# A change to a kernel

A Trainium2 kernel in raw Bass. Each change is traced through the code before it is run; then its result is given, and at the end why.

## The inputs

From the reference program:

~~~python
D_MODEL = 1024
BATCH = 1
SEQ = 256
DEPTH = 1
GROUP_HEADS = 4
HEAD_DIM = 64
GROUP_WIDTH = GROUP_HEADS * HEAD_DIM
N_GROUPS = 4
D_MIX = N_GROUPS * GROUP_WIDTH
IN_SIZES = (GROUP_WIDTH, GROUP_WIDTH, GROUP_WIDTH, GROUP_WIDTH, GROUP_HEADS, GROUP_HEADS, GROUP_WIDTH, GROUP_WIDTH, GROUP_WIDTH, GROUP_WIDTH, GROUP_WIDTH, GROUP_WIDTH, GROUP_WIDTH, GROUP_WIDTH, GROUP_WIDTH, GROUP_WIDTH)
N_IN = sum(IN_SIZES)
MLSTM_F_OFFSET = 4 * GROUP_WIDTH + GROUP_HEADS
MLSTM_CHUNK = 64
HGRN_CHUNK = 64
SCONV_WIDTH = 3
MOBA_BLOCK = 256
MOBA_TOPK = 3
MOBA_QCHUNK = 32
REL_BUCKETS = 32
REL_MAX_DIST = 128
N_MEM = 256
CROSS_HEADS = 4
CROSS_HEAD_DIM = 128
CROSS_WIDTH = CROSS_HEADS * CROSS_HEAD_DIM
D_FF = 2816
FFN_CONV_WIDTH = 3
RMS_EPS = 1e-6
NEG_BIG = -1e30
FOX_HEADS = 8
NSA_HEADS = 8
NSA_GROUPS = 2
NSA_HPG = NSA_HEADS // NSA_GROUPS
BRANCH_WIDTH = 512
N_BRANCH = 2
N_NSA_BRANCH = 3
ROPE_DIM = HEAD_DIM // 4
ROPE_THETA = 500000.0
Q_BLOCK = 128
CMP_LEN = 32
def setup_inputs(seed=0):
    out = dict(first_inputs(seed))
    for name, value in second_inputs(seed + 1).items():
        if name != "x":
            out[name + "_2"] = value
    return out
def setup_inputs(seed=0):
    import zlib
    import numpy as np
    out = dict(_drawn_inputs(seed))
    spreads = {}
    factors = {'mlstm_norm': 3.443,
     'hgrn_norm': 3.324,
     'ffn_conv_b': 8.0,
     'norm_mix_2': 8.0,
     'fox_f_bias_2': 64.0,
     'nsa_cmp_pos_2': 8.0,
     'norm_ffn_2': 8.0,
     'peer_u_2': 2.932,
     'norm_final_2': 8.122}
    for name, (base, spread) in spreads.items():
        noise = np.random.default_rng([zlib.crc32(name.encode()), seed]).standard_normal(out[name].shape)
        drawn = base * np.exp(spread * noise) if base else spread * noise
        out[name] = jnp.asarray(drawn.astype(out[name].dtype))
    for name, factor in factors.items():
        out[name] = (out[name] * factor).astype(out[name].dtype)
    return out
~~~

## The kernel

This version passes the check below. Parts that the changes do not touch are left out, as marked.

~~~python
from contextlib import ExitStack
import numpy as np
import concourse.bass as bass
from concourse import mybir
P = 128
T = 256
NT = T // P
DM = 1024
KC = DM // P
PC = 1024
NR = 4
NB = 4
HD = 64
# ... lines 14 to 108 left out
def jobs():
    out = []
    n = {}
    def job(name, sem):
        n[sem] = n.get(sem, 0) + 1
        out.append((name, sem, n[sem]))
# ... lines 115 to 204 left out
JOBS = jobs()
JOB = {name: n for n, (name, _, _) in enumerate(JOBS)}
def build(nc, a):
    with ExitStack() as ctx:
        sems = {}
        def S(name):
            if name not in sems:
                sems[name] = ctx.enter_context(nc.semaphore(name))
            return sems[name]
        BASE = -(-nc.sbuf_base // 32) * 32
        def sb(name, at, n, dt=F32):
# ... lines 216 to 220 left out
        at = 160 + wide
# ... lines 222 to 227 left out
        XH = sb("XH", at, KC * T, F32R).rearrange("p (c t) -> p c t", c=KC)
        XL = sb("XL", at + KC * T, KC * T, F32R).rearrange("p (c t) -> p c t", c=KC)
        at += 2 * KC * T
# ... lines 231 to 237 left out
        acc = ctx.enter_context(nc.psum_tensor("acc", [P, NT, 2, 512], F32))[:]
        accf = acc.rearrange("p t n c -> p t (n c)")
# ... lines 240 to 252 left out
        def C(name, lo=0, n=1):
            at, _ = COLS[name]
            return cols[:, at + lo:at + lo + n]
        ident = K("ident")
        pl = Place(0)
        x = pl.take(NT * DM).rearrange("p (t d) -> p t d", t=NT)
        const = pl.take(NCONST - 256)
        xn = pl.take(NT * DM).rearrange("p (t d) -> p t d", t=NT)
        tmp = pl.take(DM)
        gain = pl.take(DM)
        att = pl.take(3 * 1024)
        attS, attP, attT = (att[:, k * 1024:(k + 1) * 1024].rearrange("p (b n) -> p b n", b=2) for k in range(3))
        squared = att[:, 0:DM]
# ... lines 266 to 292 left out
        memr = area[:, pl.at - NT * DM:pl.at].rearrange("p (t d) -> p t d", t=NT)
        pad = pl.take(2 * 258).rearrange("p (k t) -> p k t", k=2)
        oc = hgD
        relv = gain[:, 0:512]
# ... lines 297 to 324 left out
        mg = pl.take(NT * 2 * DM).rearrange("p (t b n) -> p t b n", t=NT, b=2)
# ... lines 326 to 349 left out
        xkeep = nc.dram_tensor("xkeep", [P, NT * DM], F32).ap()
        ahead = nc.dram_tensor("ahead", [AHEAD, P, T], F32).ap()
        ss, rms_x, rms, rstd = small[:, 0:4], small[:, 4:6], small[:, 6:8], small[:, 8:10]
# ... lines 353 to 361 left out
        bank_ready = [S(f"bank{b}_ready") for b in range(NB)]
        def got(eng, name):
            n = JOB[name]
            eng.wait_ge(bank_ready[n % NB], n // NB + 1)
            return ring[:, n % NB, :]
        def stepper(eng, chain):
            counts = {}
            def link(ins, name=chain):
                counts[name] = counts.get(name, 0) + 1
                ins.then_inc(S(name), 1)
                eng.wait_ge(S(name), counts[name])
# ... lines 373 to 401 left out
        def _(pe):
            mm = nc.tensor.matmul
            def bank(name):
                n = JOB[name]
                if n >= NB:
                    _, sem, value = JOBS[n - NB]
                    pe.wait_ge(S(sem), value)
                return ring[:, n % NB, :]
            def done(ins, name):
                ins.then_inc(bank_ready[JOB[name] % NB], 1)
# ... lines 412 to 414 left out
                ins.then_inc(S("pe_fence"), 1)
                pe.wait_ge(S("pe_fence"), fences[0])
            def piece(key, k):
                q = 2 * SLOT_AT[key] + k
                pe.wait_ge(S("lo_ready"), q + 1)
                return q, q % NR
            def mm3(out, w, x, first, last, q=0):
                ins = mm(out, w[0], x[0], start=first, stop=False)
                if q > 0:
                    ins.then_inc(S("piece_free"), 1)
                mm(out, w[0], x[1], start=False, stop=False)
                return mm(out, w[1], x[0], start=False, stop=last)
            def part(b, f):
# ... lines 428 to 455 stand in the diff
                for c in range(KC):
                    ins = mm3(b[:, 1, :], part(r, lambda z: z[:, c * P:(c + 1) * P]), (XH[:, c, :], XL[:, c, :]),
                              c == 0, c == KC - 1, q if c == 0 else 0)
                done(ins, name)
            def proj_T(name, key):
                b = bank(name).rearrange("p (k t) -> p k t", k=2)
                for k in range(2):
                    q, r = piece(key, k)
                    for c in range(KC):
                        ins = mm3(b[:, k, :], part(r, lambda z: z[:, c * P:(c + 1) * P]), (XH[:, c, :], XL[:, c, :]),
                                  c == 0, c == KC - 1, q if c == 0 else 0)
                done(ins, name)
            def proj_R(name, key):
                b = bank(name).rearrange("p (t n) -> p t n", t=2)
                (q0, r0), (q1, r1_) = piece(key, 0), piece(key, 1)
                for t in range(NT):
                    tok = slice(t * P, (t + 1) * P)
                    for c in range(KC):
                        k = c % 4
                        q = q0 if (t, c) == (0, 0) else q1 if (t, c) == (1, 4) else 0
                        ins = mm3(b[:, t, :], (XH[:, c, tok], XL[:, c, tok]),
                                  part(r0 if c < 4 else r1_, lambda z: z[:, k * 256:(k + 1) * 256]),
                                  c == 0, c == KC - 1, q)
                done(ins, name)
            def proj_acc(use, keys, src):
                last = 2 * len(keys) - 1
                def products(c, q, r, t, free):
                    for n in range(2):
                        tok = slice(t * P, (t + 1) * P)
                        ins = mm3(acc[:, t, n, :], (src[0][:, c, tok], src[1][:, c, tok]),
# ... lines 486 to 488 left out
                for i, key in enumerate(keys[:-1]):
                    if use == 3:
                        pe.wait_ge(S("ffn_hidden"), 2 * i + 2)
                    for k in range(2):
                        q, r = piece(key, k)
                        for t in range(NT):
                            if i == k == 0 and use > 1:
                                pe.wait_ge(S("acc_free"), NT * (use - 2) + t + 1)
                            products(2 * i + k, q, r, t, t == 0)
                if use == 3:
                    pe.wait_ge(S("ffn_hidden"), FC)
                held = [piece(keys[-1], k) for k in range(2)]
                for t in range(NT):
                    for k, (q, r) in enumerate(held):
                        ins = products(last - 1 + k, q, r, t, t == k)
                    ins.then_inc(S("acc_ready"), 1)
            def merge_half(j, t):
# ... lines 506 to 508 left out
                tok = slice(t * P, (t + 1) * P)
                (q0, r0), (q1, r1_) = piece(("merge", j), 0), piece(("merge", j), 1)
                for c in range(KC):
                    k = c % 4
                    q = q0 if (t, c) == (0, 0) else q1 if (t, c) == (1, 4) else 0
                    ins = mm3(b, (XH[:, c, tok], XL[:, c, tok]),
                              part(r0 if c < 4 else r1_, lambda z: z[:, k * 256:(k + 1) * 256]),
                              c == 0, c == KC - 1, q)
                if t:
                    ins.then_inc(S("merge_done"), 1)
            def gate_T(out, w, lo, n):
                for c in range(KC):
                    ins = mm3(out, (w[0][:, c, lo:lo + n], w[1][:, c, lo:lo + n]), (XH[:, c, :], XL[:, c, :]),
                              c == 0, c == KC - 1)
                return ins
            def rows_to_T(name, src, c0, n=2):
                b = bank(name).rearrange("p (c t) -> p c t", c=2)
                for ci in range(n):
                    for t in range(NT):
                        ins = nc.tensor.transpose(b[:, ci, t * P:(t + 1) * P],
                                                  src[:, t, (c0 + ci) * P:(c0 + ci + 1) * P], ident)
                done(ins, name)
            def score(u):
# ... lines 532 to 535 left out
                b = bank(("score", u))
                tok = slice(t * P, (t + 1) * P)
                for i in EVEN_ODD[len(heads)]:
# ... lines 539 to 542 left out
                    r = slice((h % 2) * HD, (h % 2) * HD + HD)
# ... lines 544 to 549 left out
                    else:
                        g, hp = h // 4, h % 4
                        r = slice(g * HD, g * HD + HD)
# ... lines 553 to 557 left out
                done(ins, ("score", u))
            def turn(u):
                kind, t, heads, n = UNITS[u]
                b = bank(("turn", u))
                pe.wait_ge(S("att_exp"), u + 1)
                k = min(n, P)
                for i in range(len(heads) * n // k):
                    ins = nc.tensor.transpose(b[0:k, i * P:(i + 1) * P], attP[:, u % 2, i * k:(i + 1) * k], ident)
                done(ins, ("turn", u))
            def pv(u):
                kind, t, heads, n = UNITS[u]
                b = bank(("pv", u))
# ... lines 570 to 590 left out
                done(ins, ("pv", u))
# ... lines 592 to 616 left out
            def level(lv):
                pe.wait_ge(S("hg_x"), lv + 1)
                for t in range(NT):
                    b = bank(("hG", lv, t))
                    for h in EVEN_ODD[4]:
                        if h == 1:
                            fence(ins)
                        r = slice((h % 2) * HD, (h % 2) * HD + HD)
# ... lines 625 to 630 left out
                    done(ins, ("hG", lv, t))
            ML = [(0, [0, 1], slice(0, T)), (0, [2, 3], slice(0, T)), (1, [0, 1, 2, 3], slice(P, T))]
            def mlstm_unit(u):
                s, heads, tok = ML[u]
                n = tok.stop - tok.start
                b = bank(("mD", u))
                for i, h in enumerate(heads):
                    ins = mm(b[:, i * n:(i + 1) * n], sel4[0:4, h, :], gi[0:4, 6, tok], start=True, stop=True)
                done(ins, ("mD", u))
                b = bank(("mQK", u))
                for i in EVEN_ODD[len(heads)]:
# ... lines 642 to 644 left out
                    r = slice((h % 2) * HD, (h % 2) * HD + HD)
                    ins = mm(b[:, i * n:(i + 1) * n], TT["mk"][r, h // 2, s * P:(s + 1) * P], TT["mq"][r, h // 2, tok],
                             start=True, stop=True)
                done(ins, ("mQK", u))
            input_slot(0)
            pe.wait_ge(S("gw_split"), 1)
            gw1 = tuple(z[:, 0:64].rearrange("p (c n) -> p c n", c=KC) for z in (gwh, gwl))
            b = bank(("gate",)).rearrange("p (k t) -> p k t", k=2)
            for k in range(2):
                ins = gate_T(b[0:4, k, :], gw1, 4 * k, 4)
            done(ins, ("gate",))
            input_slot(1)
            pe.wait_ge(S("rel_ready"), 1)
            done(mm(bank(("bias",))[0:4, :], C("rel", 0, 4)[0:33], K("oh")[0:33], start=True, stop=True), ("bias",))
# ... lines 659 to 712 left out
            for i in Y_ORDER:
                src, sem, v = ((hm, "hn_done", 1), (ya, "att_out", len(ATT1)), (ho, "hn_done", 2))[i]
                pe.wait_ge(S(sem), v)
# ... lines 716 to 736 left out
            for i, key in enumerate(T2):
# ... lines 738 to 741 left out
                if i == 0:
                    gw2 = tuple(z[:, 64:320].rearrange("p (c n) -> p c n", c=KC) for z in (gwh, gwl))
                    done(gate_T(bank(("gate2",))[0:32, 0:T], gw2, 0, 32), ("gate2",))
                if i == 1:
                    pe.wait_ge(S("gate2_copied"), 1)
                    b = bank(("ngT",))
                    for t in range(NT):
                        ins = nc.tensor.transpose(b[:, 32 * t:32 * t + 32], gates2[0:32, t * P:(t + 1) * P], ident[0:32, 0:32])
                    done(ins, ("ngT",))
# ... lines 751 to 756 left out
            for i in range(3):
                b = bank(("rope", i)).rearrange("p (k t) -> p k t", k=2)
                for k in range(2):
                    ins = mm(b[:, k, :], K("rot"), t2[:, 2 * i + k, :], start=True, stop=True)
                done(ins, ("rope", i))
            pe.wait_ge(S("kw_split"), 1)
            b = bank(("crow",))[0:2 * NCMP].rearrange("p (j s n) -> p j s n", j=2, s=2)
# ... lines 764 to 773 left out
            done(ins, ("crow",))
            pe.wait_ge(S("acc_free"), NT * 3)
            merge_half(0, 0)
            pe.wait_ge(S("crow_copied"), 1)
            b = bank(("chid",))
            for j in range(2):
                for s in range(2):
                    ins = mm(b[:, 32 * j:32 * j + 30], crow[:, j, s], ident[0:30, 0:30], start=s == 0, stop=s == 1)
            done(ins, ("chid",))
            merge_half(0, 1)
            pe.wait_ge(S("chid_done"), 1)
            done(mm(bank(("ck2",))[:, 0:30], C("w2k", 0, 128), chid[:, 0, 0:30], start=True, stop=True), ("ck2",))
            def compressed_keys():
                pe.wait_ge(S("ck2_done"), 1)
                done(mm(bank(("crot",))[:, 0:30], K("rot"), ckc[:, 0, 0:30], start=True, stop=True), ("crot",))
                b = bank(("cv2",))
                for g in range(2):
                    ins = mm(b[0:NCMP, g * HD:(g + 1) * HD], chid[:, 1, g * NCMP:(g + 1) * NCMP], C("w2v", 0, 64),
                             start=True, stop=True)
                done(ins, ("cv2",))
# ... lines 794 to 802 left out
            proj_acc(5, [("branch", i) for i in range(2, 4)], (XH[:, 4:8], XL[:, 4:8]))
            for t in range(NT):
                pe.wait_ge(S("merged"), t + 1)
                for h in range(2):
                    b = bank(("mT", 2 * t + h))
                    for i in range(4):
                        c = 4 * h + i
                        ins = nc.tensor.transpose(b[:, i * P:(i + 1) * P], mg[:, t, 0, c * P:(c + 1) * P], ident)
                    done(ins, ("mT", 2 * t + h))
# ... lines 812 to 819 left out
            for t in range(NT):
                for q in range(4):
                    b = bank(("ps", t, q))
# ... lines 823 to 825 left out
                    done(ins, ("ps", t, q))
            pe.wait_ge(S("acc_free"), NT * 6)
            def hidden_ahead(n, k, chunks=range(KC)):
# ... lines 829 to 833 left out
                for c in chunks:
                    w = part(r, lambda z: z[:, c * P:(c + 1) * P])
                    ins = mm(o, w[0], XH[:, c, :], start=c == 0, stop=False)
                    if c == 0:
                        ins.then_inc(S("piece_free"), 1)
                    mm(o, w[0], XL[:, c, :], start=False, stop=False)
                    ins = mm(o, w[1], XH[:, c, :], start=False, stop=c == KC - 1)
                if chunks[-1] == KC - 1:
                    ins.then_inc(S("early_hidden"), 1)
            def routes_T(t):
# ... lines 844 to 846 left out
                for k in range(3):
                    ins = nc.tensor.transpose(turned_routes[:, k, :], rout[:, k, :], ident)
                ins.then_inc(S("routes_turned"), 1)
            pe.nop().then_inc(S("early_gelu"), 2)
# ... lines 851 to 858 left out
            for q in range(NB):
                _, sem, value = JOBS[n0 - NB + q]
                if sem != "pad_free":
                    pe.wait_ge(S(sem), value)
            pe.nop().then_inc(S("hot_used"), 2)
# ... lines 864 to 877 left out
            pe.nop().then_inc(S("ex_used"), 2)
            pe.wait_ge(S("tabled"), T // 4 + 4)
            def hidden(q, r, b):
                pe.wait_ge(S("lo_ready"), q + 1)
                for c in range(KC):
                    w = part(r, lambda z: z[:, c * P:(c + 1) * P])
                    ins = mm(ring[:, b, 0:T], w[0], XH[:, c, :], start=c == 0, stop=False)
                    if c == 0:
                        ins.then_inc(S("piece_free"), 1)
                    mm(ring[:, b, 0:T], w[0], XL[:, c, :], start=False, stop=False)
                    ins = mm(ring[:, b, 0:T], w[1], XH[:, c, :], start=False, stop=c == KC - 1)
                ins.then_inc(S("ex_hidden"), 1)
            def spread(n, b, q, r, start=False, stop=False):
                pe.wait_ge(S("lo_ready"), q + 1)
                pe.wait_ge(S("ex_coef"), n + 3)
                for t in range(NT):
                    tok = slice(t * P, (t + 1) * P)
# ... lines 895 to 902 left out
                    if stop:
                        ins.then_inc(S("acc_ready"), 1)
# ... lines 905 to 911 left out
            hidden(EC, EC % NR, 0)
            with pe.Fori(0, REST // EU - 1) as i:
                for b in range(EU):
                    q = 2 * b + 1
                    hidden(EC + q + 2 * EU * i, (EC + q) % NR, (b + 1) % EU)
                    spread(EU * i + (AHEAD + b), b, EC + q + 1 + 2 * EU * i, (EC + q + 1) % NR)
            for n in range(NKEY - EU, NKEY):
                if n < NKEY - 1:
                    hidden(piece_u(n + 1), piece_u(n + 1) % NR, (n + 1) % EU)
                spread(n, n % EU, piece_v(n), piece_v(n) % NR, stop=n == NKEY - 1)
        @block.scalar
        def _(act):
            link = stepper(act, "act_step")
            A = nc.scalar.activation
            def root_ready():
                link(A(small[:, 159:160], fixc[:, 0:1], ACT.Sqrt))
            def root_of(src, t, out):
                at = ss[:, t:t + 1] if out is rms else ss[:, NT + t:NT + t + 1]
                link(A(squared, src, ACT.Square, accum_out=at))
                link(A(out[:, t:t + 1], at, ACT.Sqrt, scale=1.0 / DM, bias=eps), "rms")
            def x_roots(resid):
                for t in range(NT):
                    act.wait_ge(S("resid" if t else "resid_first"), resid)
                    root_of(x[:, t, :], t, rms_x)
            def acc_roots(use):
                root_ready()
                for t in range(NT):
                    act.wait_ge(S("acc_ready"), NT * (use - 1) + t + 1)
                    root_of(accf[:, t, :], t, rms)
            def round_piece(q, r):
                act.wait_ge(S(f"raw{r}"), 16 * (q // NR + 1) if isinstance(q, int) else q[1])
                if not isinstance(q, int) or q >= NR:
                    act.wait_ge(S("piece_free"), (q if isinstance(q, int) else q[0]) - NR + 1)
                A(hi[:, r, :], raw[:, r, :], ACT.Copy).then_inc(S("hi_ready"), 1)
            def feed(key):
                q = 2 * SLOT_AT[key] + 2
                for q in (q, q + 1):
                    if q < npiece:
# ... lines 950 to 960 stand in the diff
                link(A(XH[:, c:c + 2, :], b, ACT.Copy), "xh_ready")
            def copy_job(name, dst, sem, func=ACT.Copy):
                b = got(act, name)
                link(A(dst, b[:, 0:dst.free_size()] if dst.ndim == 2 else
                       b.rearrange("p (k t) -> p k t", k=2)[:, :, 0:dst.shape[2]], func), sem)
            def merge_copy(j):
                act.wait_ge(S("merge_done"), j + 1)
                link(A(mg[:, :, j // 4, (j % 4) * 256:(j % 4) * 256 + 256],
                       acc[:, j % 4 // 2, j % 2, :].rearrange("p (t n) -> p t n", t=2), ACT.Copy), "merge_gated")
            def attention(units, u0):
                for i in range(len(units) + 1):
                    if i < len(units):
                        u = u0 + i
                        kind, t, heads, n = UNITS[u]
                        act.wait_ge(S("att_max"), u + 1)
                        for k in range(len(heads)):
                            ins = A(attP[:, u % 2, k * n:(k + 1) * n], attS[:, u % 2, k * n:(k + 1) * n], ACT.Exp,
                                    bias=amx[:, u % 4, k:k + 1], accum_out=asum[:, u % 4, k:k + 1])
                        link(ins, "att_exp")
                    if units is ATT3 and i == 0:
                        link(A(cvr[0:NCMP].rearrange("p g d -> p (g d)"), got(act, ("cv2",))[0:NCMP, 0:P], ACT.Copy),
# ... lines 982 to 991 left out
                    if i >= 1:
                        u = u0 + i - 1
                        kind, t, heads, n = UNITS[u]
                        b = got(act, ("turn", u))
                        k = min(n, P)
                        m = len(heads) * n // k * P
                        if u >= 2:
                            got(act, ("pv", u - 2))
                        link(A(attT[0:k, u % 2, 0:m], b[0:k, 0:m], ACT.Copy), "att_turned")
# ... lines 1001 to 1005 left out
            def load_gain(k, dst):
                act.dma_start(dst, bass.AP(a["gains"].tensor, k * DM, [[0, P], [1, DM]])).then_inc(S("ld_gain"), 16)
# ... lines 1008 to 1011 left out
            for t in range(NT):
                act.wait_ge(S(f"ld_x{t}"), 16)
                root_of(x[:, t, :], t, rms_x)
            act.wait_ge(S("ld_cols"), 16)
            link(A(gwh, cols[:, COLS["wg1"][0]:COLS["wg1"][0] + 320], ACT.Copy), "gwh_ready")
# ... lines 1017 to 1020 left out
            for t in range(NT):
                root_of(memr[:, t, :], t, rms)
            def input_copy(i):
                name = T1[i][0]
                b = got(act, ("T1", i)).rearrange("p (k t) -> p k t", k=2)
                func = {"hf": ACT.Sigmoid, "hq": ACT.Silu}.get(name, ACT.Identity)
                A(TT[name][:, 0, :], b[:, 0, :], func, bias=C("b1", 2 * i))
                link(A(TT[name][:, 1, :], b[:, 1, :], func, bias=C("b1", 2 * i + 1)), "t1_copied")
# ... lines 1029 to 1037 left out
            b = got(act, ("gate",)).rearrange("p (k t) -> p k t", k=2)
            link(A(gi[0:4, 0, :], b[0:4, 0, :], ACT.Identity, bias=C("bi")[0:4]))
            link(A(gi[0:4, 1, :], b[0:4, 1, :], ACT.Identity, bias=C("bf")[0:4]), "gates_copied")
            link(A(gi[0:4, 2, :], gi[0:4, 1, :], ACT.Abs))
            link(A(gi[0:4, 2, :], gi[0:4, 2, :], ACT.Exp, scale=-1.0))
# ... lines 1043 to 1046 left out
            link(A(relv[0:4, :], got(act, ("bias",))[0:4, :], ACT.Copy), "relvec_copied")
# ... lines 1048 to 1054 left out
            link(A(gi[0:4, 3, :], gi[0:4, 7, :], ACT.Exp, scale=-1.0), "ml_em")
# ... lines 1056 to 1068 left out
            load_gain(0, gain)
# ... lines 1070 to 1088 left out
            load_gain(1, gain)
# ... lines 1090 to 1100 left out
            load_gain(2, gain)
            norm_T(3, "g_ffn")
            act.wait_ge(S("gpad_zero"), 1)
            for f in range(FC + 1):
                if f < FC:
                    feed(("up", f))
                    b = got(act, ("up", f))
                    link(A(gpad[:, f % 2, 2:258], b[:, 0:T], ACT.Copy), "ff_gate")
# ... lines 1109 to 1118 left out
            for i in range(7):
                feed(T2[i])
                if i == 1:
                    b = got(act, ("gate2",))
                    link(A(cb[0:8, 0, :], b[0:8, 0:T], ACT.Identity, bias=C("foxb")[0:8]), "flog_copied")
                    link(A(gates2[0:32], b[0:32, 0:T], ACT.Sigmoid), "gate2_copied")
                    link(A(cb[0:8, 1, :], cb[0:8, 0, :], ACT.Abs))
                    link(A(cb[0:8, 1, :], cb[0:8, 1, :], ACT.Exp, scale=-1.0))
                    link(A(cb[0:8, 1, :], cb[0:8, 1, :], ACT.Ln, bias=1.0), "fox_ln")
                if i < 4:
                    b = got(act, ("T2", i)).rearrange("p (k t) -> p k t", k=2)
                    c = 2 * (i % 2)
                    A(foxh[0:HD, i // 2, c:c + 2, 0, :], b[0:HD], ACT.Copy)
                    link(A(foxh[HD:P, i // 2, c:c + 2, 1, :], b[HD:P], ACT.Copy), "t2_copied")
                else:
                    copy_job(("T2", i), t2[:, 2 * i - 8:2 * i - 6, :], "t2_copied")
                if i == 1:
                    link(A(ng, got(act, ("ngT",))[:, 0:64].rearrange("p (t n) -> p t n", t=NT)[:, :, 8:32], ACT.Copy), "ng_ready")
            for j, name in enumerate((("kc",), ("vc",))):
                feed(name)
                b = got(act, name).rearrange("p (k t) -> p k t", k=2)
                A(kc2[0:HD, j, :, :], b[0:HD], ACT.Copy)
                A(kc2[HD:P, j, :, T - 1:T], b[HD:P, :, T - 1:T], ACT.Copy)
                link(A(kc2[HD:P, j, :, 0:T - 1], b[HD:P, :, 1:T], ACT.Copy), "t2_copied")
# ... lines 1143 to 1149 left out
            link(A(crow.rearrange("p j s n -> p (j s n)"), got(act, ("crow",))[0:2 * NCMP], ACT.Copy), "crow_copied")
            feed(("merge", 0))
            b = got(act, ("chid",))
# ... lines 1153 to 1157 left out
            link(A(ckc[:, 0, 0:30], got(act, ("ck2",))[:, 0:30], ACT.Copy), "ck2_done")
# ... lines 1159 to 1165 left out
            for i in range(4):
                link(A(XH[:, 4 * (i % 2):4 * (i % 2) + 4, i // 2 * P:(i // 2 + 1) * P],
                       got(act, ("mT", i)).rearrange("p (c t) -> p c t", c=4), ACT.Copy), "mTh_ready")
# ... lines 1169 to 1178 left out
            for t in range(NT):
                for q in range(4):
                    b = got(act, ("ps", t, q))
                    link(A(ps[:, t, 4 * q:4 * q + 4, :].rearrange("p k n -> p (k n)"), b, ACT.Copy), "ps_copied")
# ... lines 1183 to 1193 left out
            for k in range(2):
                act.nop().then_inc(S(f"early_out{k}"), 16)
# ... lines 1196 to 1206 left out
            act.nop().then_inc(S("tabled"), 4)
            with act.Fori(0, AHEAD_TABLE // 4) as i:
                for j in range(4):
                    round_ahead(ROUTES_AT[1] + j, i)
                    for q in (2 * j, 2 * j + 1):
                        g = 8 * i + q
                        act.wait_ge(S("hot_used"), g + 3)
                        A(table[:, bass.ds(4 * g, 4), :], ring[:, q % NB, :].rearrange("p (t n) -> p t n", t=4),
                          ACT.Copy).then_inc(S("tabled"), 1)
# ... lines 1216 to 1256 left out
            load_gain(3, gain)
# ... lines 1258 to 1260 left out
        def _(pool):
            G = nc.gpsimd
            pool.wait_ge(S("acc_ready"), NT * 3)
# ... lines 1264 to 1267 left out
            def heads(e):
                return ident[0:8, 0:8].rearrange("p (c e) -> p c e", e=2)[:, :, e].unsqueeze(2).to_broadcast([8, 4, T])
# ... lines 1270 to 1276 left out
            G.tensor_copy(foxh[64:72, 0, :, 0, :], decays(4)).then_inc(S("fox_rows"), 1)
            G.tensor_copy(foxh[0:8, 0, :, 1, :], decays(4)).then_inc(S("fox_rows"), 1)
            G.tensor_copy(foxh[96:104, 1, :, 0, :], decays(5)).then_inc(S("fox_rows"), 1)
            G.tensor_copy(foxh[32:40, 1, :, 1, :], decays(5)).then_inc(S("fox_rows"), 1)
        @block.vector
        def _(dve):
            link = stepper(dve, "dve_step")
            V = nc.vector
            tt, ts, stt = V.tensor_tensor, V.tensor_scalar, V.scalar_tensor_tensor
            roots = [0]
            def inverse(t, src):
                roots[0] += 1
                dve.wait_ge(S("rms"), roots[0])
                link(V.reciprocal(rstd[:, t:t + 1], src[:, t:t + 1]))
            def normed(src, root):
                for t in range(NT):
                    inverse(t, root)
# ... lines 1294 to 1307 stand in the diff
                rest[0] += 1
                dve.wait_ge(S("xh_ready"), rest[0])
                link(tt(XL[:, c:c + 2, :], b, XH[:, c:c + 2, :].bitcast(F32), ALU.subtract), sem)
            rest = [0]
            def remainder(q, r):
                dve.wait_ge(S("hi_ready"), q + 1)
                tt(lo[:, r, :], raw[:, r, :], hi[:, r, :].bitcast(F32), ALU.subtract).then_inc(S("lo_ready"), 1)
            def feed(key):
                q = 2 * SLOT_AT[key] + 2
                remainder(q, q % NR)
                remainder(q + 1, (q + 1) % NR)
# ... lines 1319 to 1328 stand in the diff
                        u = u0 + i
                        kind, t, heads, n = UNITS[u]
                        m = len(heads)
                        b = got(dve, ("score", u))[:, 0:m * n].rearrange("p (h s) -> p h s", h=m)
                        if u >= 2:
                            dve.wait_ge(S("att_exp"), u - 1)
                        o = attS[:, u % 2, 0:m * n].rearrange("p (h s) -> p h s", h=m)
                        scale = P ** -0.5 if kind == "cross" else HD ** -0.5
                        if kind == "moba":
                            bias = (rel0 if t == 0 else rel1)[:, heads[0]:heads[0] + m, :]
                        elif kind == "cmp":
                            bias = K("maskC", t * NCMP, NCMP).unsqueeze(1).to_broadcast([P, m, n])
                        else:
                            bias = K("maskR", t * 256, n).unsqueeze(1).to_broadcast([P, m, n])
                        if kind == "cross":
                            link(ts(o, b, scale, None, ALU.mult), "att_scaled")
                        else:
                            link(stt(out=o, in0=b, scalar=scale, in1=bias, op0=ALU.mult, op1=ALU.add), "att_scaled")
                        link(V.tensor_reduce(amx[:, u % 4, 0:m], o, AX.X, ALU.max, negate=True), "att_max")
                    if units is ATT3 and i == 0:
                        link(tt(ckc[:, 1, 0:30], got(dve, ("crot",))[:, 0:30], K("sinc"), ALU.mult), "crot_done")
                        link(tt(ckc[:, 2, 0:30], ckc[:, 0, 0:30], K("cosc"), ALU.mult))
                        link(tt(ckc[:, 2, 0:30], ckc[:, 2, 0:30], ckc[:, 1, 0:30], ALU.add), "cmpk_ready")
# ... lines 1352 to 1361 left out
                    if i >= 2:
# ... lines 1363 to 1368 left out
                        if kind in ("cmp", "slc", "win"):
# ... lines 1370 to 1372 left out
                            if kind == "cmp":
                                link(ts(ars[:, 0:m], ars[:, 0:m], K("valid", t, 1), None, ALU.mult))
                        b = got(dve, ("pv", u))[:, 0:m * d].rearrange("p (h d) -> p h d", h=m)
                        r = ars[:, 0:m].unsqueeze(2).to_broadcast([P, m, d])
                        at = slice(heads[0] * d, (heads[0] + m) * d)
                        dst = {"moba": ya, "cross": oc, "fox": ofox}.get(kind, onsa)[:, t, at]
                        dst3 = dst.rearrange("p (h d) -> p h d", h=m)
                        if kind in ("slc", "win"):
                            o = ott[:, 0:m * d]
                            link(tt(o.rearrange("p (h d) -> p h d", h=m), b, r, ALU.mult))
                            link(tt(dst, dst, o, ALU.add), "att_out")
                        else:
                            link(tt(dst3, b, r, ALU.mult), "att_out")
            def head_sums(k, src):
                s8 = src.rearrange("p t (h d) -> p (t h) d", h=4)
                sq = tmp[:, 0:512].rearrange("p (k d) -> p k d", k=8)
                link(tt(sq, s8, s8, ALU.mult))
                link(V.tensor_reduce(hnm[k], sq, AX.X, ALU.add))
                link(ts(hnm[k], hnm[k], 1.0 / HD, EPS, ALU.mult, ALU.add), "hn_ms")
            def head_norm(k, src, g, gates):
                s8 = src.rearrange("p t (h d) -> p (t h) d", h=4)
# ... lines 1394 to 1396 left out
                link(tt(src, src, g.unsqueeze(1).to_broadcast([P, NT, GW]), ALU.mult))
                dve.wait_ge(S("gates_ready"), 1)
                link(tt(src, src, gates, ALU.mult), "hn_done")
# ... lines 1400 to 1407 left out
            link(tt(gwl, gw, gwh.bitcast(F32), ALU.subtract), "gw_split")
            normed(memr, rms)
            dve.wait_ge(S("ld_const"), 16)
            dve.wait_ge(S("ld_masks"), 16)
            link(V.memset(C("rel", 0, 4)[32:33], NEG), "rel_ready")
            link(V.tensor_copy(sel4[0:4], ident[0:4, 0:4].unsqueeze(2).to_broadcast([4, 4, P])), "sel_ready")
            link(tt(lbw[:, 0:2], C("lb", 0, 2), C("lb", 0, 2), ALU.subtract), "lb_shift")
# ... lines 1415 to 1418 left out
            link(ts(row[3], row[1], 0.0, None, ALU.min))
            link(tt(row[3], row[3], row[2], ALU.subtract))
            link(V.memset(row[7], 1.0))
            link(V.tensor_tensor_scan(row[4], row[7], row[3], 0.0, ALU.mult, ALU.add))
            link(tt(row[2], row[0], row[4], ALU.subtract))
# ... lines 1424 to 1426 left out
            link(ts(row[6], row[5], -1.0, None, ALU.mult))
            link(tt(row[7], row[4], row[5], ALU.add), "ml_rows")
# ... lines 1429 to 1431 left out
            link(tt(lbw[:, 6:8], lbw[:, 4:6], lbw[:, 4:6], ALU.subtract))
            link(ts(lbw[:, 0:2], lbw[:, 6:8], -1.0, 1.0, ALU.mult, ALU.add))
# ... lines 1434 to 1436 left out
            for c in range(2):
                link(ts(TT["hf"][:, c, :], TT["hf"][:, c, :], lbw[:, c:c + 1], lbw[:, 6 + c:7 + c], ALU.mult, ALU.add))
            link(ts(hgX[:, 0, :], g, 1e-18, None, ALU.max), "hg_f")
            link(ts(hk, g, -1.0, 1.0, ALU.mult, ALU.add), "hg_x")
            def exponents(lv):
                D = hgD[:, lv % 2, :]
                if lv <= 7:
# ... lines 1444 to 1447 left out
                    tt(Dv[:, :, 0:h], mid, gv[:, :, 0:h], ALU.subtract)
                    if lv <= 6:
                        link(tt(Dv[:, :, h:B], gv[:, :, h:B], mid, ALU.subtract), "hg_d")
                    else:
                        link(V.tensor_copy(Dv[:, :, h:B], gv[:, :, h:B]), "hg_d")
                else:
                    Dv, gv = (z.rearrange("p (c k t) -> p c k t", c=2, k=4) for z in (D, g))
                    last = [gv[:, :, k, 63:64].to_broadcast([P, 2, 64]) for k in range(4)]
                    tt(Dv[:, :, 1, :], last[1], gv[:, :, 1, :], ALU.subtract)
                    V.tensor_copy(Dv[:, :, 2, :], gv[:, :, 2, :])
                    tt(Dv[:, :, 3, :], gv[:, :, 3, :], last[2], ALU.add)
                    link(tt(Dv[:, :, 0, :], last[0], gv[:, :, 0, :], ALU.subtract))
                    link(tt(Dv[:, :, 0, :], Dv[:, :, 0, :], last[1], ALU.add), "hg_d")
# ... lines 1461 to 1468 left out
            def kept(lv):
                for t in range(NT):
                    b = got(dve, ("hG", lv, t)).rearrange("p (h t) -> p h t", h=4)
                    mask = K("lvl", lv * P, P).bitcast(U32).unsqueeze(1).to_broadcast([P, 4, P])
                    link(V.copy_predicated(hgA[:, t], mask, b), "hg_kept")
            def row_copy(i):
                name = R1[i][0]
                b = got(dve, ("R1", i)).rearrange("p (t n) -> p t n", t=2)
                bias = rows1[:, i * GW:(i + 1) * GW]
                if name == "mv":
                    for t in range(NT):
                        ins = tt(v1[:, t, :, 0:HD], b[:, t, :].rearrange("p (h d) -> p h d", h=4),
                                 bias.rearrange("p (h d) -> p h d", h=4), ALU.add)
                        link(ins, "r1_copied" if t else "dve_step")
                else:
                    link(tt(RR[name], b, bias.unsqueeze(1).to_broadcast([P, NT, GW]), ALU.add), "r1_copied")
            feed(IN1[3])
            dve.wait_ge(S("hg_ln"), 1)
            link(V.tensor_tensor_scan(g, K("reset"), hgX[:, 1, :], 0.0, ALU.mult, ALU.add))
# ... lines 1488 to 1499 left out
            link(V.tensor_copy(hgA[:, 2], got(dve, ("hOff",)).rearrange("p (h t) -> p h t", h=4)), "hg_off")
            link(V.tensor_copy(rc.rearrange("p q t h -> p (q t h)"), got(dve, ("mgT",))[:, 0:16]), "mgT_copied")
            ML = [(0, [0, 1], T), (0, [2, 3], T), (1, [0, 1, 2, 3], P)]
            def mlstm_arg(u):
                s, heads, n = ML[u]
                b = got(dve, ("mD", u))
                for i, h in enumerate(heads):
                    ins = stt(out=EW[:, u % 2, i * n:(i + 1) * n], in0=b[:, i * n:(i + 1) * n], scalar=rc[:, 0, s, h:h + 1],
                              in1=K("maskT", 0, n), op0=ALU.add, op1=ALU.add)
                link(ins, "ml_arg")
            def mlstm_weight(u):
                dve.wait_ge(S("ml_exp"), u + 1)
                link(stt(out=WT[:, u, :], in0=got(dve, ("mQK", u)), scalar=HD ** -0.5, in1=EW[:, u % 2, :],
# ... lines 1513 to 1520 left out
            for c in range(2):
                o = yc[:, c, :]
                link(ts(o, pad[:, c, 0:256], C("sconv", c), None, ALU.mult))
                link(stt(out=o, in0=pad[:, c, 1:257], scalar=C("sconv", 2 + c), in1=o, op0=ALU.mult, op1=ALU.add))
                link(stt(out=o, in0=pad[:, c, 2:258], scalar=C("sconv", 4 + c), in1=o, op0=ALU.mult, op1=ALU.add))
# ... lines 1526 to 1633 left out
            for br in range(2):
                feed(("branch", 2 * br))
                feed(("branch", 2 * br + 1))
                for t in range(NT):
                    dve.wait_ge(S("acc_ready"), NT * (3 + br) + t + 1)
# ... lines 1639 to 1649 left out
            for t in range(NT):
                dve.wait_ge(S("acc_ready"), NT * 5 + t + 1)
                link(tt(x[:, t, :], x[:, t, :], accf[:, t, :], ALU.add), "resid" if t else "resid_first")
            dve.nop().then_inc(S("acc_free"), NT)
# ... lines 1654 to 1758 left out
            dve.nop().then_inc(S("ex_coef"), 2)
            def coefficients(n, b, g=None, column=None):
# ... lines 1761 to 1766 left out
                tt(cl[:, b % 2, :], g, ch[:, b % 2, :].bitcast(F32), ALU.subtract).then_inc(S("ex_coef"), 1)
# ... lines 1768 to 1797 left out
            dve.nop().then_inc(S("x_wanted"), 1)
            dve.wait_ge(S("x_back"), 16)
            for t in range(NT):
                dve.wait_ge(S("acc_ready"), NT * 6 + t + 1)
# ... lines 1802 to 1810 left out
        at, w = CONST[name]
# ... lines 1812 to 1928 left out
        at, w = COLS[name]
# ... lines 1930 to 1963 left out
~~~

## The check

Each version is built for the chip and then run in the instruction-level simulator with its race detector on. The run must end, and the outputs must be finite and agree with the reference within bounds. A version can fail by a data race, a semaphore race, a deadlock, NaN or inf, wrong values, a read of memory that it has not written, or a refusal by the build. The simulator fills memory that was never written with NaN and refuses most reads of bytes that still belong to an earlier tile. The race detector takes semaphore waits and drains, with what follows from them, as order. Queue order serves between TensorE's matmuls and transposes, except in the row-tile case below; on another engine it does not order a compute instruction's write after an earlier compute instruction's read, whatever the distance. It also counts as data races, when nothing orders them, two engines on one PSUM bank and 32-partition quadrant, reads included; two matmuls from different row tiles of one tiling mode into one bank and quadrant; and two Pool instructions in which different Q7 cores both read or both write the same 16 partitions, the cores being counted from each operand's start partition. A wait on an engine's compute instruction covers its earlier compute instructions. Most reads of SBUF or PSUM bytes last written under another tensor's name are refused, padding included.

## Change 1, to the kernel above

~~~diff
--- before.py
+++ after.py
@@ -428,28 +428,28 @@
                 return f(hi[:, b, :]), f(lo[:, b, :])
             X2 = (XH, XL)
             def norm_T(k):
+                banks = [bank(("xn", k, j)).rearrange("p (i t) -> p i t", i=2) for j in range(4)]
                 for t in range(NT):
                     pe.wait_ge(S("xn_ready"), NT * k + t + 1)
-                    for h in range(2):
-                        b = bank(("xn", k, 2 * t + h))
-                        for i in range(4):
-                            c = 4 * h + i
-                            ins = nc.tensor.transpose(b[:, i * P:(i + 1) * P], xn[:, t, c * P:(c + 1) * P], ident)
-                        done(ins, ("xn", k, 2 * t + h))
+                    for c in range(KC):
+                        ins = nc.tensor.transpose(banks[c // 2][:, c % 2, t * P:(t + 1) * P], xn[:, t, c * P:(c + 1) * P],
+                                                  ident)
+                        if t and c % 2:
+                            done(ins, ("xn", k, c // 2))
             def proj_fresh(name, key, k):
                 b = bank(name).rearrange("p (k t) -> p k t", k=2)
                 q, r = piece(key, 0)
                 for c in range(KC):
-                    if c % 4 == 0:
-                        pe.wait_ge(S("xnh_ready"), 4 * k + 3 + c // 4)
+                    if c % 2 == 0:
+                        pe.wait_ge(S("xnh_ready"), 4 * k + 1 + c // 2)
                     wh, wl = part(r, lambda z: z[:, c * P:(c + 1) * P])
                     ins = mm(b[:, 0, :], wh, XH[:, c, :], start=c == 0, stop=False)
                     if c == 0 and q > 0:
                         ins.then_inc(S("piece_free"), 1)
                     mm(b[:, 0, :], wl, XH[:, c, :], start=False, stop=False)
                 for c in range(KC):
-                    if c % 4 == 0:
-                        pe.wait_ge(S("xT_ready"), 4 * k + 3 + c // 4)
+                    if c % 2 == 0:
+                        pe.wait_ge(S("xT_ready"), 4 * k + 1 + c // 2)
                     wh, _ = part(r, lambda z: z[:, c * P:(c + 1) * P])
                     mm(b[:, 0, :], wh, XL[:, c, :], start=False, stop=c == KC - 1)
                 q, r = piece(key, 1)
@@ -950,11 +950,10 @@
                         round_piece(q, q % NR)
             def norm_T(k, g):
                 for j in range(4):
-                    t, h = j // 2, j % 2
-                    b = got(act, ("xn", k, j))
-                    for i in range(4):
-                        c = 4 * h + i
-                        ins = A(XH[:, c, t * P:(t + 1) * P], b[:, i * P:(i + 1) * P], ACT.Copy, scale=C(g, c))
+                    b = got(act, ("xn", k, j)).rearrange("p (i t) -> p i t", i=2)
+                    for i in range(2):
+                        c = 2 * j + i
+                        ins = A(XH[:, c, :], b[:, i, :], ACT.Copy, scale=C(g, c))
                     link(ins, "xnh_ready")
             def turned(name, c):
                 b = got(act, name).rearrange("p (c t) -> p c t", c=2)
@@ -1294,14 +1293,12 @@
                     link(ts(xn[:, t, :], src[:, t, :], rstd[:, t:t + 1], None, ALU.mult), "xn_ready")
             def rest_norm(k, g):
                 for j in range(4):
-                    t, h = j // 2, j % 2
-                    b = got(dve, ("xn", k, j))
+                    b = got(dve, ("xn", k, j)).rearrange("p (i t) -> p i t", i=2)
                     dve.wait_ge(S("xnh_ready"), 4 * k + j + 1)
-                    for i in range(4):
-                        c = 4 * h + i
-                        at = slice(t * P, (t + 1) * P)
-                        ins = stt(out=XL[:, c, at], in0=b[:, i * P:(i + 1) * P], scalar=C(g, c),
-                                  in1=XH[:, c, at].bitcast(F32), op0=ALU.mult, op1=ALU.subtract)
+                    for i in range(2):
+                        c = 2 * j + i
+                        ins = stt(out=XL[:, c, :], in0=b[:, i, :], scalar=C(g, c),
+                                  in1=XH[:, c, :].bitcast(F32), op0=ALU.mult, op1=ALU.subtract)
                     link(ins, "xT_ready")
             def rest_turned(name, c, sem):
                 b = got(dve, name).rearrange("p (c t) -> p c t", c=2)
@@ -1319,10 +1316,12 @@
             def post_norm(use):
                 dve.wait_ge(S("ld_gain"), 16 * use)
                 for t in range(NT):
+                    dve.wait_ge(S("acc_ready"), NT * (use - 1) + t + 1)
+                    link(tt(tmp, accf[:, t, :], gain, ALU.mult), "acc_gained")
                     inverse(t, rms)
-                    link(stt(out=tmp, in0=accf[:, t, :], scalar=rstd[:, t:t + 1], in1=gain, op0=ALU.mult, op1=ALU.mult),
-                         "acc_free")
-                    link(tt(x[:, t, :], x[:, t, :], tmp, ALU.add), "resid" if t else "resid_first")
+                    link(stt(out=x[:, t, :], in0=tmp, scalar=rstd[:, t:t + 1], in1=x[:, t, :], op0=ALU.mult, op1=ALU.add),
+                         "resid" if t else "resid_first")
+                    dve.nop().then_inc(S("acc_free"), 1)
             def attention(units, u0):
                 for i in range(len(units) + 2):
                     if i < len(units):
~~~

### Trace

**Step 1. The diff, hunk by hunk.**
- PE `norm_T`: takes four ring banks at once as `banks`. Job `("xn", k, j)` now holds chunks 2j and 2j+1 for all 256 tokens, where it held four chunks of one token half.
- PE `proj_fresh`: waits on `xnh_ready` and `xT_ready` every two chunks, at `4 * k + 1 + c // 2`.
- ACT `norm_T`: job j writes `XH[:, 2j:2j+2, :]`, two instructions of 256 columns.
- DVE `rest_norm`: the same regrouping for `XL`.
- DVE `post_norm`: adds a wait on `acc_ready`, then a product `tmp = accf[:, t, :] * gain` with new semaphore `acc_gained`. `inverse(t, rms)` follows, then one `stt` into `x`, then a `dve.nop()` that raises `acc_free`.

**Step 2. Bank indices and completion in PE `norm_T`.** Four consecutive jobs with NB = 4 give four different banks. A bank of 512 fp32 viewed as (i=2, t=256) takes index `[c % 2, t*128:(t+1)*128]`.
- c=0, t=0: bank 0, columns 0..127.
- c=3, t=0: bank 1, columns 256..383.
- c=7, t=1: bank 3, columns 384..511.

`done` fires at t=1 with c=1, 3, 5, 7, for jobs 0, 1, 2, 3. That is one increment per bank, as before. The increment rides on the last transpose of the bank. PE matmuls complete in program order according to the Trainium skill's page "TensorE: Matmul & The Clock Gate", so the t=0 transposes are covered.

**Step 3. Can taking all four banks early deadlock?** `bank` for job n waits for the release of job n-4, so the four calls wait for n-4 to n-1. All of those are earlier jobs whose matmuls PE has already issued. None is an xn job of this same group, so the group does not wait on itself. The consumers' earlier order is partly left out, but xn work on DVE and ACT does not feed those earlier jobs in the printed lines. No cycle appears. The release table in `jobs()` is left out; the number of xn jobs stays four.

**Step 4. Counts in `proj_fresh`.** For k=0, ACT raises `xnh_ready` to 1, 2, 3, 4 after chunks 1, 3, 5, 7. PE waits 1 before c=0, 2 before c=2, 3 before c=4 and 4 before c=6. Job j covers exactly chunks 2j and 2j+1, so each wait matches the chunks read next. `xT_ready` runs the same way. For k=1 the values are 5..8. The offsets hold.

**Step 5. Writers of XH and XL.** ACT's two writes go to distinct chunks, and the `link` sits on the second. A wait on a compute instruction covers its engine's earlier compute instructions. DVE reads the ring bank only after `xnh_ready >= 4k + j + 1`, so ACT's read of that bank has ended. Overwriting old XH is ordered after PE's earlier reads by `bank_ready`, raised by a later PE instruction. Scale `C(g, c)` is still per chunk with the same c. The operands keep their memories and legal shapes. This half of the change is sound.

**Step 6. `post_norm`: who else reads `accf`?** ACT's `acc_roots(use)` is printed in full. After `root_ready()` it does, for each t, `act.wait_ge(S("acc_ready"), NT * (use - 1) + t + 1)` and then `root_of(accf[:, t, :], t, rms)`. Its first instruction is `A(squared, src, ACT.Square, ...)`, a PSUM read of `acc[:, t, 0:2, :]`, two full banks on all four quadrants.

In the old DVE code, `inverse(t, rms)` came before the `stt` that read `accf`. It waits on `rms`, raised by ACT's Sqrt after the Square was itself waited for through `act_step`. That ordered the two reads.

**Step 7. Is the new read ordered by anything?** Take use=1, t=0. DVE waits `ld_gain >= 16` and `acc_ready >= 1`, then issues `tt(tmp, accf[:, 0, :], gain, ALU.mult)`. ACT waits `acc_ready >= 1`, then issues the Square of `accf[:, 0, :]`. Both are released by the same PE increment.
- Does DVE wait for ACT? The `rms` wait now comes after the `tt`. Only the gain load, issued on the ACT queue, could add order. That load is not the Square, and its semaphore is raised by the DMA when data lands, which says nothing of a later ACT read.
- Does ACT wait for DVE? That would need a wait on `acc_gained`. `acc_roots` is printed with no such wait and the diff adds none. An unchanged left-out line cannot wait on it either, because the version before the change never raises that name.

For t=1, DVE has passed `inverse(0, rms)`, so ACT's t=0 work is over. ACT's Square of `accf[:, 1, :]` and DVE's product again wait only on `acc_ready >= 2`. The same pair is unordered.

**Step 8. Does a read against a read matter?** The Trainium skill's page "PSUM — Partial Sum Buffer" states that ScalarE and VectorE on one bank and quadrant together raise `PSUM_COLLISION`, with reads against reads included, and that colliding readers mostly get wrong data. The check also counts it as a data race. Both readers span the same two banks and 128 partitions, so no quadrant separates them.

**Step 9. The rest of `post_norm`.** Is the `nop` increment of `acc_free` premature? The `tt` and the `stt` both go through `link`, whose `eng.wait_ge` holds DVE until they complete, and the `rms` wait covers ACT's Square. The nop therefore fires after both readers. Its count stays one per t. `tmp` is rewritten for t=1 only after the linked `stt` of t=0. `stt` computes `tmp * rstd + x` in place at matching elements. That equals the old value up to rounding, so the arithmetic closes.

**Step 10. Ranking.** The regrouped transposes look sound, and no deadlock or bad value follows from them. The product moved ahead of `inverse(t, rms)` shares PSUM banks with ACT's Square with no order either way. It does so at every `post_norm` call paired with `acc_roots`, on any schedule as the detector judges order. The forecast is a data race through a PSUM bank conflict, at the first `post_norm`.

Verdict before the run: it fails with a data race (chance of passing: 4 in 100).

### Result

The version failed with a data race.

~~~text
PsumBankConflict: PSUM bank conflict (core 0): Activation READ(acc) and the earlier DVE READ(acc) both use PSUM bank 4, partitions 0-31, and nothing orders them: the earlier instruction is DVE instruction #216 and engine Activation is only synchronized with DVE instructions through #213.
Prior Instruction I-9372 : DVE TensorTensor wait:S[acc_ready]>=1 out=[dt.float32@sb_area_59_set+7664:[[35000, 128], [1, 1024]]] in=[dt.float32@acc_set:[[2048, 128], [1, 1024]], dt.float32@sb_area_59_set+8688:[[35000, 128], [1, 1024]]] op=AluOpType.mult  update:S[acc_gained]++1
Current Instruction I-7025 : ACT Activation wait:S[acc_ready]>=1 out=[dt.float32@sb_area_59_set+9712:[[35000, 128], [1, 1024]], dt.float32@sb_small_49_set:[[160, 128], [1, 1]]] in=[dt.float32@acc_set:[[2048, 128], [1, 1024]], 0, 1, 0] func=ActivationFunctionType.Square  update:S[act_step]++1
~~~

## Trying a fix

Step 7 found it: ACT's Square and DVE #216, the product raising acc_gained, both wait only acc_ready>=1; Activation knows DVE through #213. DVE needs an ACT signal from Square, before Sqrt. Linking the product to acc_free also restores link's local count, which the nop bypassed.

~~~diff
--- before.py
+++ after.py
@@ -926,7 +926,7 @@
             def root_ready():
                 link(A(small[:, 159:160], fixc[:, 0:1], ACT.Sqrt))
-            def root_of(src, t, out):
+            def root_of(src, t, out, name="act_step"):
                 at = ss[:, t:t + 1] if out is rms else ss[:, NT + t:NT + t + 1]
-                link(A(squared, src, ACT.Square, accum_out=at))
+                link(A(squared, src, ACT.Square, accum_out=at), name)
                 link(A(out[:, t:t + 1], at, ACT.Sqrt, scale=1.0 / DM, bias=eps), "rms")
             def x_roots(resid):
@@ -938,5 +938,5 @@
                 for t in range(NT):
                     act.wait_ge(S("acc_ready"), NT * (use - 1) + t + 1)
-                    root_of(accf[:, t, :], t, rms)
+                    root_of(accf[:, t, :], t, rms, "acc_squared")
             def round_piece(q, r):
                 act.wait_ge(S(f"raw{r}"), 16 * (q // NR + 1) if isinstance(q, int) else q[1])
@@ -1317,10 +1317,9 @@
                 dve.wait_ge(S("ld_gain"), 16 * use)
                 for t in range(NT):
-                    dve.wait_ge(S("acc_ready"), NT * (use - 1) + t + 1)
-                    link(tt(tmp, accf[:, t, :], gain, ALU.mult), "acc_gained")
+                    dve.wait_ge(S("acc_squared"), NT * (use - 1) + t + 1)
+                    link(tt(tmp, accf[:, t, :], gain, ALU.mult), "acc_free")
                     inverse(t, rms)
                     link(stt(out=x[:, t, :], in0=tmp, scalar=rstd[:, t:t + 1], in1=x[:, t, :], op0=ALU.mult, op1=ALU.add),
                          "resid" if t else "resid_first")
-                    dve.nop().then_inc(S("acc_free"), 1)
             def attention(units, u0):
                 for i in range(len(units) + 2):
~~~

Each product now follows its own Square, which itself follows acc_ready, while the Sqrt may still run beside it. The product is then the last accumulator reader, so acc_free may ride on it, once per t. The main risk is a left-out acc_roots call that does not match post_norm's use, or a left-out user of a changed semaphore; the regrouped transposes could also hide a fault. These look unlikely. Chance of passing: 85 in 100.

The patched version passed the check.

The pass bears out the `acc_squared` order for every `post_norm` call that the check ran; the patched version was not run on a chip. It cures the fault and gives up only the product's overlap with the `Square`, keeping the one with the `Sqrt`. Moving `acc_free` onto the product was not tested alone. Whether `link`'s lower count had done harm rests on left-out lines.

## Why change 1 failed

Before the change, `inverse(t, rms)` stood ahead of DVE's read of `accf`. The `rms` increment comes from the `Sqrt`, issued after `link` had waited for the `Square`, so that wait kept the two reads apart.

The rule is in the check, and the Trainium skill's page "PSUM — Partial Sum Buffer" agrees. On a chip the same fault would arise whenever the two reads overlap (not run).

The trace in hindsight. The forecast was right. Step 7 decided it, and step 8 supplied the read-against-read rule. The message bears out the dismissal of the gain load: it says that nothing orders the two reads. Step 3 rested partly on left-out consumer order and the left-out table in `jobs()`; the patched version keeps the four early `bank` calls and passes, so they bring no deadlock. In step 9 the order and the number of the `acc_free` increments hold, since the linked `stt` and the `rms` wait precede the `nop`. The step did not look at the count that `link` keeps for that name, which the `nop` does not raise; whether a left-out line depends on it is not shown.

To carry over. When a PSUM read is moved ahead of a wait on another engine's result, check whether that wait also kept the other engine's read of the same bank and quadrant apart. One matmul semaphore that releases two readers does not by itself order them with each other.
